# A change to a kernel

A Trainium2 kernel in Tile. Each change is traced through the code before it is run; then its result is given, and at the end why.

## The inputs

From the reference program:

~~~python
D_MODEL = 1024
BATCH = 1
SEQ = 128
DEPTH = 1
DEC_BATCH = 1
DEC_SEQ = 512
PAST_LEN = 256
GRID_W = 64
D_MIX = D_MODEL
D_A = D_MIX // 2
D_B = D_MIX - D_A
H_A = 4
H_B = 4
DV_A = D_A // H_A
DK_A = DV_A // 2
DV_B = D_B // H_B
DK_B = DV_B // 2
R_ALPHA = 16
TAU_GLA = 16.0
CONV_K = 3
CHUNK = 64
D_FF = 4 * D_MODEL
EPS = 1e-6
SPLIT_SIZES = (H_A * DK_A, H_A * DK_A, D_A, D_A, 2 * R_ALPHA,
               H_B * DK_B, H_B * DK_B, D_B, D_B, 4 * H_B)
D_IN = sum(SPLIT_SIZES)
kernel_name = "hybrid_gla_mlstm_diffusion_step"
_drawn_inputs = setup_inputs
def setup_inputs(seed: int = 0) -> dict:
    key = jax.random.key(seed)
    ks = jax.random.split(key, 24)
    f32 = jnp.float32
    def nrm(k, shape, scale):
        return jax.random.normal(k, shape, f32) * scale
    gate_offset = jnp.array([0.0, 3.0, 0.0, 3.0], f32)[None, :, None]
    return {
        "x_prompt": nrm(ks[0], (BATCH, SEQ, D_MODEL), 1.0),
        "x_sample": nrm(ks[1], (DEC_BATCH, DEC_SEQ, D_MODEL), 1.0),
        "c": nrm(ks[2], (DEC_BATCH, D_MODEL), 1.0),
        "state_gla": nrm(ks[3], (DEC_BATCH, DEPTH, 2, H_A, DK_A, DV_A), 0.5),
        "state_mlstm_C": nrm(ks[4], (DEC_BATCH, DEPTH, 2, H_B, DK_B, DV_B), 0.5),
        "state_mlstm_n": jnp.abs(nrm(ks[5], (DEC_BATCH, DEPTH, 2, H_B, DK_B), 0.5)),
        "state_mlstm_m": nrm(ks[6], (DEC_BATCH, DEPTH, 2, H_B), 0.5),
        "c_ctx": nrm(ks[7], (D_MODEL,), 1.0),
        "w_ada": nrm(ks[8], (DEPTH, D_MODEL, 6 * D_MODEL), 0.5 * D_MODEL ** -0.5),
        "b_ada": nrm(ks[9], (DEPTH, 6 * D_MODEL), 0.02),
        "norm1_w": 1.0 + nrm(ks[10], (DEPTH, D_MODEL), 0.02),
        "norm2_w": 1.0 + nrm(ks[11], (DEPTH, D_MODEL), 0.02),
        "w_in": nrm(ks[12], (DEPTH, D_MODEL, D_IN), D_MODEL ** -0.5),
        "w_alpha2": nrm(ks[13], (DEPTH, 2, R_ALPHA, H_A * DK_A), R_ALPHA ** -0.5),
        "b_alpha": nrm(ks[14], (DEPTH, 2, H_A * DK_A), 0.1),
        "b_mgate": gate_offset + nrm(ks[15], (DEPTH, 4, H_B), 0.1),
        "conv_w": nrm(ks[16], (DEPTH, CONV_K, CONV_K, 2 * H_B * DK_B), 1.0 / CONV_K),
        "gnorm_a_w": 1.0 + nrm(ks[17], (DEPTH, D_A), 0.02),
        "gnorm_b_w": 1.0 + nrm(ks[18], (DEPTH, D_B), 0.02),
        "w_out": nrm(ks[19], (DEPTH, D_MIX, D_MODEL), D_MIX ** -0.5),
        "w_ff1": nrm(ks[20], (DEPTH, D_MODEL, D_FF), D_MODEL ** -0.5),
        "w_ff2": nrm(ks[21], (DEPTH, D_FF, D_MODEL), D_FF ** -0.5),
        "final_norm_w": 1.0 + nrm(ks[22], (D_MODEL,), 0.02),
    }
def setup_inputs(seed=0):
    import zlib
    import numpy as np
    out = dict(_drawn_inputs(seed))
    spreads = {}
    factors = {'state_gla': 8.0,
     'state_mlstm_C': 8.0,
     'state_mlstm_n': 21.42,
     'state_mlstm_m': 8.0,
     'norm2_w': 6.131,
     'gnorm_a_w': 32.727,
     'gnorm_b_w': 40.258,
     'final_norm_w': 8.044}
    for name, (base, spread) in spreads.items():
        noise = np.random.default_rng([zlib.crc32(name.encode()), seed]).standard_normal(out[name].shape)
        drawn = base * np.exp(spread * noise) if base else spread * noise
        out[name] = __import__('jax').numpy.asarray(drawn.astype(out[name].dtype))
    for name, factor in factors.items():
        out[name] = (out[name] * factor).astype(out[name].dtype)
    return out
~~~

## The kernel

This version passes the check below. Parts that the changes do not touch are left out, as marked.

~~~python
from contextlib import ExitStack
import numpy as np
import concourse.bacc as bacc
import concourse.bass as bass
import concourse.tile as tile
from concourse import mybir
from concourse._compat import with_exitstack
from concourse.bass_utils import run_bass_kernel_spmd
F32 = mybir.dt.float32
F32R = mybir.dt.float32r
BF16 = mybir.dt.bfloat16
U8 = mybir.dt.uint8
AF = mybir.ActivationFunctionType
ALU = mybir.AluOpType
PSUM = bass.MemoryType.PSUM
P = 128
D = 1024
NT = 5
T = NT * P
DFF = 4096
KT = D // P
EPS = 1e-6
SPANS = ((0, 384), (384, 640))
CONDS = ((0, 0, P), (1, P, T))
GW = 64
AHEAD = 2
ROWS = 8
NEG = -1.0e30
MAIN_SET = "natural_log_exp_and_others"
CB_COND, CB_N1, CB_N2, CB_BAL, CB_CONV, CB_GN, CB_BIG, CB_BFG, CB_M0, CB_BA, CB_FN, CB_SC, CB_W = 0, 256, 264, 272, 276, 312, 320, 321, 322, 323, 371, 379, 381
KB_ID, KB_LM, KB_W = 0, 128, 320
def const_blob():
    k = np.zeros((P, KB_W), np.float32)
    k[:, KB_ID:KB_ID + P] = np.eye(P)
    s32 = (np.arange(P) % 32)[:, None]
    t32 = np.arange(32)[None, :]
    for i, m in enumerate((1, 2, 4, 8, 16)):
        k[:, KB_LM + 32 * i:KB_LM + 32 * (i + 1)] = (s32 // (2 * m) == t32 // (2 * m)) & (s32 // m != t32 // m)
    k[:, KB_LM + 160:KB_LM + 192] = s32 == t32
    return k
@with_exitstack
def hybrid_step(ctx: ExitStack, tc: tile.TileContext, I, O):
# ... lines 43 to 45 left out
    tt = dve.tensor_tensor
    stt = dve.scalar_tensor_tensor
    mm = nc.tensor.matmul
    dramp = ctx.enter_context(tc.tile_pool(name="dramp", bufs=1, space=bass.MemoryType.DRAM))
    const = ctx.enter_context(tc.tile_pool(name="const", bufs=1))
    hp = ctx.enter_context(tc.tile_pool(name="hp", bufs=1))
    stp = ctx.enter_context(tc.tile_pool(name="stp", bufs=2))
    whp = ctx.enter_context(tc.tile_pool(name="whp", bufs=3))
    wlp = ctx.enter_context(tc.tile_pool(name="wlp", bufs=3))
    sm = ctx.enter_context(tc.tile_pool(name="sm", bufs=4))
    pm = ctx.enter_context(tc.tile_pool(name="pm", bufs=3, space=PSUM))
    pxx = ExitStack()
    pools = {"px": pxx.enter_context(tc.tile_pool(name="pxs", bufs=3, space=PSUM, reuse_waits="tile"))}
    def bank(name):
        return pm.tile([P, 512], F32, tag="mm", name=name)
    def xbank(name):
        return pools["px"].tile([P, 512], F32, tag="mx", name=name)
    order = mybir.DependencyInfo(mybir.DependencyClass.NoSync, mybir.DependencyReason.DATA)
    tables = {"set": None, "users": []}
    def behind(late, early):
        tc.add_manual_dep(late, early.name, order, reason="issue order")
    def act(out, in_, func, **kw):
        ins = nc.scalar.activation(out, in_, func, **kw)
        if func in (AF.Exp, AF.Ln, AF.Silu, AF.Sigmoid):
            behind(ins.ins, tables["set"])
            tables["users"].append(ins.ins)
        return ins
    def act_set(name):
        ins = nc.scalar.preload_act_table_set(name).ins
        for u in tables["users"]:
            behind(ins, u)
        tables["set"], tables["users"] = ins, []
    def load(out, src):
        tc.keep_in_program_order(nc.sync.dma_start(out=out, in_=src))
    act_set("silu_and_others")
    cb = const.tile([P, CB_W], F32, name="cb")
    kb = const.tile([P, KB_W], F32, name="kb")
    ident = kb[:, KB_ID:KB_ID + P]
    def split_l(dst, src, hi, eng=None):
        (eng or dve).tensor_tensor(out=dst, in0=src, in1=hi.bitcast(F32), op=ALU.subtract)
    wpools = [(whp, wlp)]
# ... lines 87 to 96 left out
    def fetch():
        src, scale = todo.pop(0)
        st = stp.tile([P, 1024], F32, tag="st", name="st")
# ... lines 100 to 102 left out
        wh = hp_.tile([P, 1024], F32R, tag="wh", name="wh")
        wl = lp_.tile([P, 1024], F32R, tag="wl", name="wl")
# ... lines 105 to 115 left out
    def weights():
        with tc.high_priority():
            while todo and len(ready) <= AHEAD:
                fetch()
        return ready.pop(0)
    def three(out, ah, al, bh, bl, start, stop):
        mm(out, lhsT=ah, rhs=bh, start=start, stop=False)
        mm(out, lhsT=ah, rhs=bl, start=False, stop=False)
        mm(out, lhsT=al, rhs=bh, start=False, stop=stop)
    def rstd(ss, n, width, name):
        v = sm.tile([P, width], F32, tag="rs_v%d" % width, name=name + "_v")
        ts(out=v, in0=ss, scalar1=1.0 / n, scalar2=EPS, op0=ALU.mult, op1=ALU.add)
        r = sm.tile([P, width], F32, tag="rs_r%d" % width, name=name + "_r")
        act(r, v, AF.Ln)
        act(r, r, AF.Exp, scale=-0.5)
        t = sm.tile([P, width], F32, tag="rs_t%d" % width, name=name + "_t")
        tt(out=t, in0=r, in1=r, op=ALU.mult)
        stt(out=t, in0=t, scalar=-0.5, in1=v, op0=ALU.mult, op1=ALU.mult)
        stt(out=r, in0=t, scalar=1.5, in1=r, op0=ALU.add, op1=ALU.mult)
        return r
    def sum_mm(ps, parts, lo, hi, start=True, stop=True):
        for i, a in enumerate(parts):
            mm(ps[:, 0:hi - lo], lhsT=ones, rhs=a[:, lo:hi], start=start and i == 0, stop=stop and i == len(parts) - 1)
    def rstd_all(ps, r, v, t, lo, hi):
        n = hi - lo
        s = slice(lo, hi)
        act(r[:, s], ps[:, 0:n], AF.Ln, scale=1.0 / D, bias=eps)
        ts(out=v[:, s], in0=ps[:, 0:n], scalar1=1.0 / D, scalar2=EPS, op0=ALU.mult, op1=ALU.add)
        act(r[:, s], r[:, s], AF.Exp, scale=-0.5)
        tt(out=t[:, s], in0=r[:, s], in1=r[:, s], op=ALU.mult)
        stt(out=t[:, s], in0=t[:, s], scalar=-0.5, in1=v[:, s], op0=ALU.mult, op1=ALU.mult)
        stt(out=r[:, s], in0=t[:, s], scalar=1.5, in1=r[:, s], op0=ALU.add, op1=ALU.mult)
    eps = const.tile([P, 1], F32, name="eps")
    nc.gpsimd.memset(eps, EPS)
    ones = const.tile([P, P], F32, name="ones")
    nc.gpsimd.memset(ones, 1.0)
    twos = const.tile([P, 32], F32, name="twos")
    nc.gpsimd.memset(twos, 2.0)
    wz = const.tile([P, 512], BF16, name="wz")
    nc.gpsimd.memset(wz, 0.0)
    hH = hp.tile([P, KT, T + 2], F32R, name="hH")
    hL = hp.tile([P, KT, T + 2], F32R, name="hL")
    AB = const.tile([P, 6, KT, 2], F32, name="AB")
    SH1, SC1, G1, SH2, SC2, G2 = range(6)
    sc = const.tile([P, KT, 32], F32, name="sc")
    su = ExitStack()
    sup = su.enter_context(tc.tile_pool(name="sup", bufs=1, reuse_waits="tile"))
    wx = sup.tile([P, KT, 48], F32, name="wx")
    xT = sup.tile([P, KT, T], F32, name="xT")
# ... lines 165 to 170 left out
    wal0 = sup.tile([96, 512], F32, name="wal0")
    wal = const.tile([96, 512], F32R, name="wal")
# ... lines 173 to 175 left out
    b1c = const.tile([P, 2, KT], F32, name="b1c")
# ... lines 177 to 179 left out
    for k in range(KT):
        jk = sup.tile([P, T], F32, tag="jk", bufs=4, name="jk")
# ... lines 182 to 185 left out
    r1 = sup.tile([P, T], F32, name="r1")
    v1 = sup.tile([P, T], F32, name="v1")
    sqt = sup.tile([P, T], F32, name="sqt")
    def modulate(src, k):
        tmp = sup.tile([P, T], F32, tag="mt", bufs=2, name="mt")
        for cnd, lo, hi in CONDS:
            a, b = AB[:, SC1, k, cnd:cnd + 1], AB[:, SH1, k, cnd:cnd + 1]
            stt(out=tmp[:, lo:hi], in0=src[:, lo:hi], scalar=a, in1=r1[:, lo:hi], op0=ALU.mult, op1=ALU.mult)
            act(hH[:, k, lo:hi], tmp[:, lo:hi], AF.Identity, bias=b)
            stt(out=hL[:, k, lo:hi], in0=tmp[:, lo:hi], scalar=b, in1=hH[:, k, lo:hi].bitcast(F32),
                op0=ALU.add, op1=ALU.subtract)
    def ada_mm(pa, rnd, sts, n=512):
        m = 1024 // n
        for i in range(4):
            mm(pa[32 * i:32 * i + 32, 0:n], lhsT=sc[:, 4 * rnd + i, :],
               rhs=sts[i // m][:, n * (i % m):n * (i % m) + n], start=(rnd == 0), stop=(rnd == 1))
    def ada_cols(pa, parts, mr):
        nk = sum(n for _, _, n in parts)
        act(mr, pa[:, 0:P * nk], AF.Copy)
        pt = xbank("adat")
        for i in range(nk):
            mm(pt[:, 2 * i:2 * i + 2], lhsT=mr[:, i * P:(i + 1) * P], rhs=cb[:, CB_SC:CB_SC + 2], start=True, stop=True)
        v = pt[:, 0:2 * nk].rearrange("p (i m) -> p i m", m=2)
        i0 = 0
        for g, k0, n in parts:
            k = slice(k0, k0 + n)
            def bc(ap):
                return ap[:, k].unsqueeze(2).to_broadcast([P, n, 2])
            o = AB[:, g, k, :]
            if g in (SC1, SC2):
                tt(out=o, in0=v[:, i0:i0 + n, :], in1=bc(b1c[:, 0 if g == SC1 else 1, :]), op=ALU.add)
                nw = CB_N1 if g == SC1 else CB_N2
                tt(out=o, in0=o, in1=bc(cb[:, nw:nw + 8]), op=ALU.mult)
            else:
                tt(out=o, in0=v[:, i0:i0 + n, :], in1=bc(cb[:, CB_BA + 8 * g:CB_BA + 8 * g + 8]), op=ALU.add)
            i0 += n
    def feat_banks(name):
        a, b, c_ = bank(name + "a"), bank(name + "b"), bank(name + "c")
        return ((a[:, 0:384], c_[:, 0:256]), (b[:, 0:384], c_[:, 256:512]))
    def feat_flags(k, f, hf):
        return k == 0 and (hf == 0 or f == 0), k == KT - 1 and (hf == 0 or f == 1)
    wxs = sup.tile([P, KT, 112], F32R, name="wxs")
    nc.gpsimd.memset(wxs.bitcast(F32), 0.0)
    b0 = feat_banks("b0")
    bx = [pools["px"].tile([P, 512], F32, tag="bx%d" % i, bufs=1, name="bx%d" % i) for i in range(2)]
    w0 = []
    def ada_first(k):
        sts = []
        for r in range(2):
            st = sup.tile([P, 1024], F32, tag="sta", bufs=8, name="sta")
# ... lines 236 to 241 left out
        if k % 2 == 0:
            q = k // 2
            st0 = sup.tile([P, 512], F32, tag="st0", bufs=2, name="st0")
            s = slice(512 * (q % 2), 512 * (q % 2) + 512)
            load(st0, I["win0"][0, q // 2, :, s])
            if q % 2 == 0:
                w0.append((whp.tile([P, 1024], F32R, tag="wh", name="wh0"),
                           wlp.tile([P, 1024], F32R, tag="wl", name="wl0")))
            act(w0[-1][0][:, s], st0, AF.Copy)
            split_l(w0[-1][1][:, s], st0, w0[-1][0][:, s], nc.gpsimd)
        pa = xbank("ada")
# ... lines 253 to 255 left out
    def ada_first_cols(k, pa):
        ada_cols(pa, ((SH1, k, 1), (SC1, k, 1)), sup.tile([P, 256], F32, tag="mr", bufs=2, name="mr"))
    def first_mm(k):
        wh0, wl0 = w0[k // 4]
        for i, (w, h) in enumerate(((wh0, hH), (wl0, hH), (wh0, hL))):
            for f in range(2):
                o = (k % 4) * 256 + f * P
                for hf, (lo, hi) in enumerate(SPANS):
                    first, last = feat_flags(k, f, hf)
                    mm(b0[f][hf], lhsT=w[:, o:o + P], rhs=h[:, k, lo:hi], start=first and i == 0, stop=last and i == 2)
    def keep_warm(n):
        for i in range(n):
            mm(bx[0], lhsT=wz[:, 0:P], rhs=wz, start=True, stop=True)
    def extra_mm(k):
        for hf, (lo, hi) in enumerate(SPANS):
            for hl in (0, 1) if k == 0 else (1, 0):
                m = 48 if hl else 112
                mm(bx[hf][0:m, 0:hi - lo], lhsT=wxs[:, k, 0:m], rhs=(hH, hL)[hl][:, k, lo:hi],
                   start=k == 0 and not hl, stop=k == KT - 1 and not hl)
    with tc.manual_schedule(engines={mybir.EngineType.PE}):
# ... lines 276 to 280 left out
        for hf, (lo, hi) in enumerate(SPANS):
# ... lines 282 to 324 left out
        first_mm(7)
    def evac_qk(pair, p, both=False):
        for f in range(2):
            for hf, (lo, hi) in enumerate(SPANS):
                o, w = zqk[:, p, 1 - f, lo:hi], 0.125 if f == 0 else 1.0
                if both and hf == 1:
                    ts(out=o, in0=pair[f][hf], scalar1=w, scalar2=None, op0=ALU.mult)
                else:
                    act(o, pair[f][hf], AF.Copy, scale=w)
# ... lines 334 to 339 left out
    keep = keep_st.enter_context(tc.tile_pool(name="keep", bufs=1, side="right", reuse_waits="tile"))
    big = mix.enter_context(tc.tile_pool(name="big", bufs=1, reuse_waits="tile"))
    t2p = mix.enter_context(tc.tile_pool(name="t2p", bufs=8, reuse_waits="tile"))
    def t2(name, n=512, dt=F32):
        return t2p.tile([P, n], dt, tag="t2", name=name)
    zqk = keep.tile([P, 2, 2, T], F32, tag="P1", name="zqk")
    igT = big.tile([P, T], F32, tag="igT", name="igT")
    lfT = big.tile([P, T], F32, tag="lfT", name="lfT")
    for t_ in (igT, lfT):
        nc.gpsimd.memset(t_, 0.0)
    gr = big.tile([48, T], F32, tag="gr", name="gr")
    ras = big.tile([96, T], F32R, tag="E", bufs=3, name="ras")
    for hf, (lo, hi) in enumerate(SPANS):
        n = hi - lo
        act(gr[:, lo:hi], bx[hf][64:112, 0:n], AF.Copy)
        tt(out=gr[:, lo:hi], in0=bx[hf][0:48, 0:n], in1=gr[:, lo:hi], op=ALU.add)
        act(ras[0:32, lo:hi], gr[0:32, lo:hi], AF.Copy)
        act(ras[64:96, lo:hi], gr[0:32, lo:hi], AF.Copy)
        split_l(ras[32:64, lo:hi], gr[0:32, lo:hi], ras[0:32, lo:hi])
    evac_qk(b0, 0, True)
    pxx.close()
    pxx = ctx.enter_context(ExitStack())
    pools["px"] = pxx.enter_context(tc.tile_pool(name="px", bufs=4, space=PSUM, reuse_waits="tile"))
    pools["ada"] = pxx.enter_context(tc.tile_pool(name="pada", bufs=1, space=PSUM, reuse_waits="tile"))
    for z in range(2):
        nc.gpsimd.dma_start(out=igT[32 * z:32 * z + 4, :], in_=gr[32 + 8 * z:36 + 8 * z, :])
        nc.gpsimd.dma_start(out=lfT[32 * z:32 * z + 4, :], in_=gr[36 + 8 * z:40 + 8 * z, :])
    def ada_steps():
        for b in range(4):
            pa = pools["ada"].tile([P, 512], F32, tag="ada", name="ada2")
            for rnd in range(2):
                with tc.high_priority():
                    sts = []
                    for kk in range(2):
                        st = stp.tile([P, 1024], F32, tag="sta", name="sta2")
                        load(st, I["ada"][b, 2 * rnd + kk])
                        sts.append(st)
                    ada_mm(pa, rnd, sts)
                if rnd == 0:
                    yield
            ada_cols(pa, (((G1, SC2)[b // 2], 4 * (b % 2), 4),), t2("mr2"))
            yield
    ada_it = ada_steps()
    def h_part(k, lo, hi):
        return hH[:, k, lo:hi], hL[:, k, lo:hi]
    def proj_feat(name, evac, mixin=False, part=h_part):
        acc = feat_banks(name)
        for kk in range(2):
            wh, wl = weights()
            for f in range(2):
                for hf, (lo, hi) in enumerate(SPANS):
                    for k4 in range(4):
                        k = 4 * kk + k4
                        o = k4 * 256 + f * P
                        bh, bl = part(k, lo, hi)
                        three(acc[f][hf], wh[:, o:o + P], wl[:, o:o + P], bh, bl, *feat_flags(k, f, hf))
            if mixin:
                next(ada_it, None)
        with tc.high_priority():
            evac(acc)
    def proj_half(name, evac, mixin=False):
        acc = [bank(name + "%d" % i) for i in range(3)]
        for kk in range(2):
            wh, wl = weights()
            for c in range(NT):
                o = acc[c // 2][:, 256 * (c % 2):256 * (c % 2) + 256]
                for k4 in range(4):
                    k = 4 * kk + k4
                    s = slice(256 * k4, 256 * k4 + 256)
                    three(o, hH[:, k, c * P:(c + 1) * P], hL[:, k, c * P:(c + 1) * P], wh[:, s], wl[:, s],
                          k == 0 and c % 2 == 0, k == KT - 1 and (c % 2 == 1 or c == NT - 1))
            if mixin:
                next(ada_it, None)
        with tc.high_priority():
            for i in range(3):
                n = 2 if i < 2 else 1
                evac(2 * i, n, acc[i][:, 0:256 * n].rearrange("p (c v) -> p c v", v=256))
    def proj_tok(dst, mixin=False, halves=(0, 1)):
        for hf in halves:
            proj_half("pt",
                      lambda c, n, a: act(dst[:, c:c + n, 256 * hf:256 * hf + 256], a, AF.Copy), mixin)
    rm = big.tile([P, T], F32, tag="rm", name="rm")
    nc.gpsimd.memset(rm, 1.0)
    nc.gpsimd.memset(rm.rearrange("p (c t) -> p c t", t=P)[:, :, 0:1], 0.0)
    lmask = const.tile([P, 6, 32], U8, name="lmask")
    dve.tensor_copy(lmask, kb[:, KB_LM:KB_LM + 192].rearrange("p (i t) -> p i t", t=32))
    bg = keep.tile([P, 2, 2, T], F32, tag="P3", name="bg")
    SA = big.tile([P, NT, 4, P], F32, tag="P4", name="SA")
    va = keep.tile([P, NT, 512], F32, tag="P2", name="va")
    def etile(name, dt=F32):
        return big.tile([P, 2, T], dt, tag="E", bufs=3, name=name)
    def chunks(ap):
        return ap.rearrange("p (c t) -> p c t", t=P)
    ebl = const.tile([P, 4, NT], F32, name="ebl")
# ... lines 434 to 446 left out
        tt(out=bg[:, p], in0=bg[:, p], in1=ua, op=ALU.subtract)
    proj_feat("b1", lambda acc: evac_qk(acc, 1), True)
# ... lines 449 to 459 left out
        tt(out=e1[:, 0, :], in0=e1[:, 0, :], in1=Q0, op=ALU.mult)
        x1 = etile("x1")[:, 0, :]
        x1v, kv, qv = (a.rearrange("p (n j) -> p n j", j=2) for a in (x1, K0, e1[:, 0, :]))
        tt(out=x1v, in0=kv[:, :, ::-1], in1=qv, op=ALU.mult)
# ... lines 464 to 478 left out
    def diag_scores(Kx, Qx, name):
        out = []
        for h2 in range(2):
            ps = xbank(name)
            r = slice(64 * h2, 64 * h2 + 64)
            for c in range(NT):
                for b in range(4):
                    s = slice(c * P + 32 * b, c * P + 32 * b + 32)
                    mm(ps[32 * b:32 * b + 32, c * 32:c * 32 + 32], lhsT=Kx[r, s], rhs=Qx[r, s],
                       start=True, stop=True)
            out.append(ps[:, 0:160].rearrange("p (c t) -> p c t", t=32))
        return out
    def merge(p, i, ps):
        for h2 in range(2):
            dve.copy_predicated(sds[p][:, h2], lmask[:, i:i + 1, :].to_broadcast([P, NT, 32]), ps[h2])
    def level(p, m):
        e = etile("e%d" % m)
        n = T // (2 * m)
        def halves(ap):
            return ap.rearrange("p (n h m) -> p n h m", h=2, m=m)
        fv, bv, ek, eq = halves(bg[:, p, 0, :]), halves(bg[:, p, 1, :]), halves(e[:, 0, :]), halves(e[:, 1, :])
        rf = fv[:, :, 0, m - 1:m].to_broadcast([P, n, m])
        rb = bv[:, :, 1, 0:1].to_broadcast([P, n, m])
        tt(out=ek[:, :, 0, :], in0=rf, in1=fv[:, :, 0, :], op=ALU.subtract)
        tt(out=ek[:, :, 1, :], in0=rb, in1=bv[:, :, 1, :], op=ALU.subtract)
        tt(out=eq[:, :, 0, :], in0=bv[:, :, 0, :], in1=rb, op=ALU.subtract)
        tt(out=eq[:, :, 1, :], in0=fv[:, :, 1, :], in1=rf, op=ALU.subtract)
        act(e, e, AF.Exp, scale=1.0 / 16.0)
        tt(out=e, in0=e, in1=zqk[:, p], op=ALU.mult)
# ... lines 508 to 558 left out
        tt(out=e, in0=e, in1=zqk[:, p, 0:1, :].to_broadcast([P, 2, T]), op=ALU.mult)
# ... lines 560 to 565 left out
    proj_tok(va, True)
    def stile(name):
        return big.tile([P, 4, 129], F32, tag="S", bufs=4, name=name)
    def step_chunks(j):
        return (0, 0) if j < 0 else (1 + j, 4 - j)
    S = [None] + [stile("S%d" % c) for c in range(1, NT)]
# ... lines 572 to 601 left out
    def head_norm(views, ss_name):
        ss = sm.tile([P, 4], F32, tag="hss", name=ss_name)
        jk = t2("hjk")
        for h in range(4):
            act(jk[:, h * P:(h + 1) * P], views[h], AF.Square, accum_out=ss[:, h:h + 1])
        return rstd(ss, P, 4, ss_name)
    def gla_out(c):
        po = [xbank("oa%d" % i) for i in range(2)]
        tk = slice(c * P, (c + 1) * P)
        for p in range(2):
            o = [t_[:, p * P:(p + 1) * P] for t_ in po]
            for h2 in range(2):
                h = 2 * p + h2
                mm(o[h2], lhsT=SA[:, c, h, :], rhs=va[:, c, h * P:(h + 1) * P], start=True, stop=(c == 0))
                if c > 0:
                    mm(o[h2], lhsT=bg[:, p, h2, tk], rhs=S[c][:, h, 0:P], start=False, stop=True)
        return [po[h % 2][:, (h // 2) * P:(h // 2 + 1) * P] for h in range(4)]
# ... lines 619 to 623 left out
    gdr = dramp.tile([2, 2, 4, T], F32, name="gdr")
    R = slice(0, 36)
    er = etile("er")
    lx = er[:, 0, :]
    FT = er[:, 1, :]
# ... lines 629 to 637 left out
    tt(out=lfT[R], in0=lfT[R], in1=lx[R], op=ALU.subtract)
# ... lines 639 to 641 left out
        def dirv(ap, lo, hi):
            return ap[r, lo:hi] if z == 0 else ap[r, lo:hi][:, ::-1]
# ... lines 644 to 652 left out
    mp = const.tile([P, NT], F32, name="mp")
# ... lines 654 to 662 left out
    tt(out=igT[R], in0=igT[R], in1=FT[R], op=ALU.subtract)
    tt(out=FT[R], in0=FT[R], in1=mT[R], op=ALU.subtract)
    tt(out=chunks(lfT[R]), in0=chunks(FT[R]), in1=mp[R].unsqueeze(2).to_broadcast([36, NT, P]), op=ALU.add)
# ... lines 666 to 670 left out
        tt(out=chunks(t4[64 + 32 * z:64 + 32 * z + 4]), in0=chunks(igT[r]),
           in1=chunks(FT[r])[:, :, col:col + 1].to_broadcast([4, NT, P]), op=ALU.add)
# ... lines 673 to 684 left out
    cin = big.tile([P, 4, T], F32, tag="P5", name="cin")
    cout = big.tile([P, 4, T], F32, tag="P4", name="cout")
    for fh in range(2):
        def evac_c(acc):
            for f in range(2):
                for hf, (lo, hi) in enumerate(SPANS):
                    act(cin[:, 2 * fh + f, lo:hi], acc[f][hf], AF.Copy)
        proj_feat("cf", evac_c, False)
    for f in range(4):
        def wtap(dy, dx):
            i = CB_CONV + 9 * f + 3 * (dy + 1) + dx + 1
            return cb[:, i:i + 1]
        act(cout[:, f, :], cin[:, f, :], AF.Copy, scale=wtap(0, 0))
        iv = cin[:, f, P:T].rearrange("p (y x) -> p y x", x=GW)
        ov = cout[:, f, P:T].rearrange("p (y x) -> p y x", x=GW)
# ... lines 700 to 703 left out
        for dy in (-1, 0, 1):
            for dx in (-1, 0, 1):
# ... lines 706 to 708 left out
                x0, x1 = max(0, -dx), GW - max(0, dx)
                stt(out=ov[:, y0:y1, x0:x1], in0=iv[:, y0 + dy:y1 + dy, x0 + dx:x1 + dx], scalar=wtap(dy, dx),
                    in1=ov[:, y0:y1, x0:x1], op0=ALU.mult, op1=ALU.add)
    act_set("silu_and_others")
    act(cout, cout, AF.Silu)
    act_set(MAIN_SET)
    ts(out=cout[:, 0:2, :], in0=cout[:, 0:2, :], scalar1=0.125, scalar2=None, op0=ALU.mult)
    vb = keep.tile([P, NT, 4, 129], F32, tag="P6", name="vb")
    nc.gpsimd.memset(vb[:, :, :, P:P + 1], 1.0)
    for hf in range(2):
        def evac_v(c, n, a):
            for i in range(n):
                act(vb[:, c + i, 2 * hf:2 * hf + 2, 0:P], a[:, i, :].rearrange("p (h v) -> p h v", v=P), AF.Copy)
        proj_half("vb", evac_v, True)
    pt4 = xbank("pt4")
    for c in range(NT):
        nc.tensor.transpose(pt4[:, c * 100:(c + 1) * 100], t4[0:100, c * P:(c + 1) * P], ident[0:100, 0:100])
    ew = const.tile([P, NT, 100], F32, name="ew")
# ... lines 727 to 730 left out
    acol = const.tile([P, NT, 36], F32, name="acol")
    act(acol, pta[:, 0:180].rearrange("p (c w) -> p c w", w=36), AF.Copy)
    qw = big.tile([P, 2, 2, 512], F32, tag="P5", name="qw")
    abl = const.tile([P, 2, 2, 4], F32, name="abl")
# ... lines 735 to 740 left out
    C = [stile("C0")]
    nc.scalar.dma_start(out=C[0], in_=I["smls"])
    def mls_update(j):
        cs = step_chunks(j)
        pk = xbank("ktb")
        for z in range(2):
            for p in range(2):
                nc.tensor.transpose(pk[:, (2 * z + p) * P:(2 * z + p + 1) * P],
                                    cout[:, 2 + p, cs[z] * P:(cs[z] + 1) * P], ident)
        kt = t2("ktb")
        for z in range(2):
            s_ = slice(256 * z, 256 * z + 256)
            tt(out=kt[:, s_].rearrange("p (h d) -> p h d", d=64), in0=pk[:, s_].rearrange("p (h d) -> p h d", d=64),
               in1=ew[:, cs[z], 64 + 32 * z:68 + 32 * z].unsqueeze(2).to_broadcast([P, 4, 64]), op=ALU.mult)
        dst = stile("C%d" % (j + 1)) if j >= 0 else t2("cp", 516).rearrange("p (i v) -> p i v", v=129)
        for z in range(2):
            pu = xbank("upb")
            for p in range(2):
                for h2 in range(2):
                    h = 2 * p + h2
                    mm(pu[64 * h2:64 * h2 + 64, p * 129:p * 129 + 129],
                       lhsT=kt[:, 256 * z + 64 * h:256 * z + 64 * h + 64], rhs=vb[:, cs[z], h, :],
                       start=True, stop=True)
            if j < 0:
                act(dst[:, 2 * z:2 * z + 2, :], pu[:, 0:258].rearrange("p (a v) -> p a v", v=129), AF.Copy)
            else:
                for p in range(2):
                    stt(out=dst[:, 2 * z + p, :], in0=C[j][:, 2 * z + p, :],
                        scalar=abl[:, z, p, cs[z] - 1:cs[z]], in1=pu[:, p * 129:p * 129 + 129],
                        op0=ALU.mult, op1=ALU.add)
        if j < 0:
            nc.scalar.dma_start(out=O["out_3"], in_=dst)
        else:
            C.append(dst)
    for j in range(-1, 3):
        mls_update(j)
    for _ in ada_it:
        pass
    zga = keep.tile([P, NT, 512], F32, tag="P1", name="zga")
    pxx.close()
    pxx = ExitStack()
    psc = pxx.enter_context(tc.tile_pool(name="psc", bufs=2, space=PSUM, reuse_waits="tile"))
    pno = pxx.enter_context(tc.tile_pool(name="pno", bufs=3, space=PSUM, reuse_waits="tile"))
    zob = keep.tile([P, NT, 512], F32, tag="P3", name="zob")
    def mls_scores(c):
# ... lines 786 to 800 left out
        pq = [psc.tile([P, 512], F32, tag="sc", name="pq") for h2 in range(2)]
# ... lines 802 to 810 left out
    def mls_out(c, sbs):
        nb = etile("nb").rearrange("p z t -> p (z t)")[:, 0:1032].rearrange("p (z h v) -> p z h v", z=2, v=129)
        rows = [slice(0, 64), slice(64, P)]
        for z in range(2):
            pn = [pno.tile([P, 512], F32, tag="pn", name="pn") for h2 in range(2)]
# ... lines 816 to 826 left out
        den = sm.tile([P, 2, 4], F32, tag="den", name="den")
        dv = nb[:, :, :, P]
        stt(out=den, in0=dv, scalar=-1.0, in1=dv, op0=ALU.mult, op1=ALU.max)
        tt(out=den, in0=den, in1=ew[:, c, 0:64].rearrange("p (z w) -> p z w", w=32)[:, :, 0:4], op=ALU.max)
        dve.reciprocal(den, den)
        tt(out=nb[:, :, :, 0:P], in0=nb[:, :, :, 0:P], in1=den.unsqueeze(3).to_broadcast([P, 2, 4, P]), op=ALU.mult)
        hs = t2("hs")
        tt(out=hs.rearrange("p (h v) -> p h v", v=P), in0=nb[:, 0, :, 0:P], in1=nb[:, 1, :, 0:P], op=ALU.add)
        return hs
    sq = [mls_scores(0), mls_scores(1)]
    for c in range(NT):
# ... lines 838 to 841 left out
        for h in range(4):
            s = slice(h * P, (h + 1) * P)
            ts(out=vb[:, c, h, 0:P], in0=hs[:, s], scalar1=r[:, h:h + 1], scalar2=None, op0=ALU.mult)
    proj_tok(zga, halves=(0, 1))
    def ob_half(hf):
        s = slice(256 * hf, 256 * hf + 256)
        proj_half("ob", lambda c, n, a: act(zob[:, c:c + n, s], a, AF.Sigmoid if hf else AF.Copy))
    ob_half(0)
    pxx.close()
    pools["px"] = ctx.enter_context(tc.tile_pool(name="px2", bufs=5, space=PSUM, reuse_waits="tile"))
    mix.close()
    ffp = ctx.enter_context(tc.tile_pool(name="ffp", bufs=1, reuse_waits="tile"))
    xr = ffp.tile([P, KT, T], F32, name="xr")
    for k in range(KT):
        nc.scalar.dma_start(out=xr[:, k, :], in_=I["xT"][k])
    opst = ctx.enter_context(ExitStack())
    opp = opst.enter_context(tc.tile_pool(name="opp", bufs=1, reuse_waits="tile"))
    va4 = va.rearrange("p c (h v) -> p c h v", v=P)
    zga4 = zga.rearrange("p c (h v) -> p c h v", v=P)
    zob4 = zob.rearrange("p c (h v) -> p c h v", v=P)
    outs = [tuple(opp.tile([P, 4, T], F32R, name="oa" + n) for n in "HL")]
    def gate_out(src, gate, out, c, h0, n):
        v = src[:, c, h0:h0 + n, 0:P]
        tt(out=v, in0=v, in1=gate[:, c, h0:h0 + n], op=ALU.mult)
        pt = xbank("oT")
        for i in range(n):
            nc.tensor.transpose(pt[:, i * P:(i + 1) * P], v[:, i, :], ident)
        t_ = pt[:, 0:P * n].rearrange("p (i t) -> p i t", t=P)
        oh_, ol_ = (o[:, h0:h0 + n, c * P:(c + 1) * P] for o in out)
        act(oh_, t_, AF.Copy)
        split_l(ol_, t_, oh_)
    def silu_rows(cr):
        nc.scalar.dma_start(out=cr[:, 0:2, :], in_=I["crep"])
        for n in range(2):
            act(cr[:, 2, :], cr[:, n, :], AF.Sigmoid)
            nc.gpsimd.tensor_tensor(out=cr[:, n, :], in0=cr[:, n, :], in1=cr[:, 2, :], op=ALU.mult)
        return cr
    def ada_dot(g, ft):
        st = stp.tile([P, 1024], F32, tag="sta", name="stg")
        nc.gpsimd.dma_start(out=st, in_=I["adag"][0 if g == SH2 else 1, ft])
        for n in range(2):
            a = AB[:, g, ft, n:n + 1]
            stt(out=cr[:, 2, :], in0=st, scalar=1.0, in1=cr[:, n, :], op0=ALU.mult, op1=ALU.mult, accum_out=a)
            tt(out=a, in0=a, in1=cb[:, CB_BA + 8 * g + ft:CB_BA + 8 * g + ft + 1], op=ALU.add)
    act_set("silu_and_others")
    for c in range(NT):
        act(zga[:, c], zga[:, c], AF.Silu)
        gate_out(va4, zga4, outs[0], c, 0, 4)
    act_set("sigmoid_and_others")
    outs.append(tuple(keep.tile([P, 4, T], F32R, tag=t, name="ob" + t) for t in ("P2", "P1")))
    for hf in range(2):
        s = slice(256 * hf, 256 * hf + 256)
        if hf or False:
            ob_half(hf)
        for c in range(NT):
            if hf == 0:
                act(zob[:, c, s], zob[:, c, s], AF.Sigmoid)
            gate_out(vb, zob4, outs[1], c, 2 * hf, 2)
    cr = silu_rows(opp.tile([P, 3, 1024], F32, name="cr"))
    act_set(MAIN_SET)
    def o_part(k, lo, hi):
        return tuple(t_[:, k % 4, lo:hi] for t_ in outs[k // 4])
    def pieces(lo, hi):
        return [(c, max(a, lo), min(b, hi)) for c, a, b in CONDS if max(a, lo) < min(b, hi)]
    sq2 = ffp.tile([P, T], F32, name="sq2")
    def square_add(acc, src, k, lo, hi):
        if k == 0:
            act(acc[:, lo:hi], src[:, lo:hi], AF.Square)
        else:
            jk = ffp.tile([P, T], F32, tag="u", bufs=2, name="jk2")
            act(jk[:, lo:hi], src[:, lo:hi], AF.Square)
            tt(out=acc[:, lo:hi], in0=acc[:, lo:hi], in1=jk[:, lo:hi], op=ALU.add)
    for k in range(KT):
        ada_dot(SH2, k)
        dve.tensor_copy(hH[:, k, T:T + 2], AB[:, SH2, k, :])
        split_l(hL[:, k, T:T + 2], AB[:, SH2, k, :], hH[:, k, T:T + 2])
    for b in range(4):
        def evac_o(acc):
            for f in range(2):
                k = 2 * b + f
                for hf, (lo, hi) in enumerate(SPANS):
                    for c, p0, p1 in pieces(lo, hi):
                        stt(out=xr[:, k, p0:p1], in0=acc[f][hf][:, p0 - lo:p1 - lo], scalar=AB[:, G1, k, c:c + 1],
                            in1=xr[:, k, p0:p1], op0=ALU.mult, op1=ALU.add)
# ... lines 926 to 934 left out
    r2 = ffp.tile([P, T], F32, name="r2")
    v2 = ffp.tile([P, T], F32, name="v2")
    for lo, hi in SPANS:
# ... lines 938 to 942 left out
    ff = ctx.enter_context(tc.tile_pool(name="ff", bufs=1, reuse_waits="tile"))
    whp2 = ctx.enter_context(tc.tile_pool(name="whp2", bufs=2, reuse_waits="tile"))
    wlp2 = ctx.enter_context(tc.tile_pool(name="wlp2", bufs=2, reuse_waits="tile"))
    wpools[:] = [(whp, wlp), (whp2, wlp2)] * 2 + [(whp, wlp)]
    FSP = ((0, 384), (384, T + 2))
    def ff1(g):
        gh = ff.tile([P, 4, T], F32R, tag="gh", bufs=2, name="gh")
        gl = ff.tile([P, 4, T], F32R, tag="gl", bufs=2, name="gl")
        for f in range(4):
            wh, wl = weights()
            u = ffp.tile([P, T], F32, tag="u", bufs=2, name="u")
            ub = sm.tile([P, 2], F32, tag="ub", name="ub")
            pss = []
            for hf, (lo, hi) in enumerate(FSP):
                ps = (xbank if g == 0 and f % 2 else bank)("ff1")
                for k in range(KT):
                    three(ps[:, 0:hi - lo], wh[:, k * P:(k + 1) * P], wl[:, k * P:(k + 1) * P],
                          hH[:, k, lo:hi], hL[:, k, lo:hi], k == 0, k == KT - 1)
                h_ = min(hi, T)
                tt(out=u[:, lo:h_], in0=ps[:, 0:h_ - lo], in1=r2[:, lo:h_], op=ALU.mult)
                if hf == 1:
                    dve.tensor_copy(ub, ps[:, T - lo:T + 2 - lo])
            for c, p0, p1 in CONDS:
                act(u[:, p0:p1], u[:, p0:p1], AF.Relu, bias=ub[:, c:c + 1])
            act(u, u, AF.Square)
            act(gh[:, f, :], u, AF.Copy)
            split_l(gl[:, f, :], u, gh[:, f, :])
        return gh, gl
    cr = ff.tile([P, KT, T], F32, tag="y", name="cr").rearrange("p k t -> p (k t)")[:, 0:3072]
    act_set("sigmoid_and_others")
    cr = silu_rows(cr.rearrange("p (i k) -> p i k", k=1024))
    act_set(MAIN_SET)
    def ff2(g, gh, gl, spans, evac):
        w = [weights() for i in range(4)]
        for lo, hi in spans:
            for ft in range(KT):
                wh, wl = w[ft // 2]
                for l2, h2 in ((l, h) for l, h in SPANS if lo <= l and h <= hi):
                    ps = xbank("ff2")
                    for k in range(4):
                        o = k * 256 + (ft % 2) * P
                        three(ps[:, 0:h2 - l2], wh[:, o:o + P], wl[:, o:o + P], gh[:, k, l2:h2], gl[:, k, l2:h2],
                              k == 0, k == 3)
                    evac(ft, l2, h2, ps)
    def acc_y(g):
        def ev(ft, lo, hi, ps):
            if g == 0:
                act(y[:, ft, lo:hi], ps[:, 0:hi - lo], AF.Copy)
            else:
                tt(out=y[:, ft, lo:hi], in0=ps[:, 0:hi - lo], in1=y[:, ft, lo:hi], op=ALU.add)
        return ev
    prev = None
    for g in range(8):
        cur = ff1(g)
        if g == 0:
            for ft in range(KT):
                ada_dot(G2, ft)
            y = ff.tile([P, KT, T], F32, tag="y", name="y")
        if prev is not None:
            ff2(g - 1, *prev, ((0, T),), acc_y(g - 1))
        prev = cur
    for ft in range(KT):
# ... lines 1005 to 1007 left out
    def last(ft, lo, hi, ps):
# ... lines 1009 to 1014 left out
        jk = ffp.tile([P, T], F32, tag="u", bufs=2, name="jk3")
# ... lines 1016 to 1031 left out
def lay_out(x_prompt, x_sample, c, state_gla, state_mlstm_C, state_mlstm_n, state_mlstm_m, c_ctx, w_ada, b_ada,
# ... lines 1033 to 1035 left out
    def col(v):
        return np.asarray(v, f).reshape(-1, P).T
# ... lines 1038 to 1040 left out
    cb = np.zeros((P, CB_W), f)
# ... lines 1042 to 1059 left out
    wa = np.asarray(w_ada, f).reshape(D, 6 * D)
# ... lines 1061 to 1063 left out
    for n in range(2):
        cb[n::32, CB_SC + n] = 1.0
    a["ada0"] = np.ascontiguousarray(wa[:, 0:2 * D].reshape(2, 4, P, 2, 8, P).transpose(4, 0, 2, 1, 3, 5)).reshape(8, 2, P, 1024)
    cols = [slice(i * D, i * D + D) for i in range(6)]
    wg = np.concatenate([wa[:, cols[2]], wa[:, cols[4]]], axis=1)
    a["ada"] = np.ascontiguousarray(wg.reshape(4, 2, P, 4, 512).transpose(3, 0, 2, 1, 4)).reshape(4, 4, P, 1024)
    a["adag"] = np.stack([np.ascontiguousarray(wa[:, cols[i]].T).reshape(KT, P, 1024) for i in (3, 5)])
    a["crep"] = np.tile(np.stack([np.asarray(c_ctx, f).reshape(D), np.asarray(c, f).reshape(D)]), (P, 1, 1))
    wi = np.asarray(w_in, f).reshape(D, -1)
    halves = [np.concatenate([wi[:, o + P * p:o + P * p + P] for o in (0, 256)], axis=1) for p in range(2)]
    a["win0"] = np.ascontiguousarray(np.stack(halves).reshape(2, 2, 4, P, 256).transpose(0, 1, 3, 2, 4)).reshape(2, 2, P, 1024)
    halves = [wi[:, 1568 + 256 * i:1568 + 256 * i + 256] for i in range(2)]
    a["winc"] = np.ascontiguousarray(np.stack(halves).reshape(2, 2, 4, P, 256).transpose(0, 1, 3, 2, 4)).reshape(2, 2, P, 1024)
# ... lines 1077 to 1083 left out
    a["walpha"] = np.tile(wal.reshape(32, 512), (3, 1))
# ... lines 1085 to 1096 left out
OUTS = {"out_y": (KT, P, T), "out_2": (P, 512), "out_3": (P, 4, 129), "out_5": (2, 4)}
def kernel(**inputs):
    arrays = lay_out(**inputs)
    nc = bacc.Bacc("TRN2", target_bir_lowering=False, num_devices=1)
    I = {n: nc.dram_tensor("in_%s_dram" % n, v.shape, mybir.dt.from_np(v.dtype), kind="ExternalInput").ap()
         for n, v in arrays.items()}
    O = {n: nc.dram_tensor("%s_dram" % n, s, F32, kind="ExternalOutput").ap() for n, s in OUTS.items()}
# ... lines 1104 to 1115 left out
~~~

## The check

Each version is built for the chip and then run in the instruction-level simulator with its race detector on. The run must end, and the outputs must be finite and agree with the reference within bounds. A version can fail by a data race, a semaphore race, a deadlock, NaN or inf, wrong values, a read of memory that it has not written, or a refusal by the build. The simulator fills memory that was never written with NaN and refuses most reads of bytes that still belong to an earlier tile. Tile gives a tile its slot at its first write; tiles of one tag take their slots in the order in which the code first writes them, while other ready work may be reordered; a deadlock over slots is found when the kernel is built.

## Change 1, to the kernel above

~~~diff
--- before.py
+++ after.py
@@ -343,46 +343,46 @@
     def t2(name, n=512, dt=F32):
         return t2p.tile([P, n], dt, tag="t2", name=name)
     zqk = keep.tile([P, 2, 2, T], F32, tag="P1", name="zqk")
-    igT = big.tile([P, T], F32, tag="igT", name="igT")
-    lfT = big.tile([P, T], F32, tag="lfT", name="lfT")
+    gts = keep.tile([P, 4, T], F32, tag="P6", name="gts")
+    igT, lfT, rm, gr = (gts[:, i, :] for i in range(4))
     for t_ in (igT, lfT):
         nc.gpsimd.memset(t_, 0.0)
-    gr = big.tile([48, T], F32, tag="gr", name="gr")
     ras = big.tile([96, T], F32R, tag="E", bufs=3, name="ras")
     for hf, (lo, hi) in enumerate(SPANS):
         n = hi - lo
-        act(gr[:, lo:hi], bx[hf][64:112, 0:n], AF.Copy)
-        tt(out=gr[:, lo:hi], in0=bx[hf][0:48, 0:n], in1=gr[:, lo:hi], op=ALU.add)
+        act(gr[0:48, lo:hi], bx[hf][64:112, 0:n], AF.Copy)
+        tt(out=gr[0:48, lo:hi], in0=bx[hf][0:48, 0:n], in1=gr[0:48, lo:hi], op=ALU.add)
         act(ras[0:32, lo:hi], gr[0:32, lo:hi], AF.Copy)
         act(ras[64:96, lo:hi], gr[0:32, lo:hi], AF.Copy)
         split_l(ras[32:64, lo:hi], gr[0:32, lo:hi], ras[0:32, lo:hi])
     evac_qk(b0, 0, True)
     pxx.close()
     pxx = ctx.enter_context(ExitStack())
-    pools["px"] = pxx.enter_context(tc.tile_pool(name="px", bufs=4, space=PSUM, reuse_waits="tile"))
-    pools["ada"] = pxx.enter_context(tc.tile_pool(name="pada", bufs=1, space=PSUM, reuse_waits="tile"))
+    pools["px"] = pxx.enter_context(tc.tile_pool(name="px", bufs=5, space=PSUM, reuse_waits="tile"))
     for z in range(2):
         nc.gpsimd.dma_start(out=igT[32 * z:32 * z + 4, :], in_=gr[32 + 8 * z:36 + 8 * z, :])
         nc.gpsimd.dma_start(out=lfT[32 * z:32 * z + 4, :], in_=gr[36 + 8 * z:40 + 8 * z, :])
-    def ada_steps():
-        for b in range(4):
-            pa = pools["ada"].tile([P, 512], F32, tag="ada", name="ada2")
-            for rnd in range(2):
-                with tc.high_priority():
-                    sts = []
-                    for kk in range(2):
-                        st = stp.tile([P, 1024], F32, tag="sta", name="sta2")
-                        load(st, I["ada"][b, 2 * rnd + kk])
-                        sts.append(st)
-                    ada_mm(pa, rnd, sts)
-                if rnd == 0:
-                    yield
-            ada_cols(pa, (((G1, SC2)[b // 2], 4 * (b % 2), 4),), t2("mr2"))
-            yield
-    ada_it = ada_steps()
+    spool = [big, 3]
+    DOTS = (G1, SC2, SH2, G2)
+    def silu_rows(cr, tmp):
+        nc.scalar.dma_start(out=cr, in_=I["crep"])
+        for n in range(2):
+            act(tmp, cr[:, n, :], AF.Sigmoid)
+            nc.gpsimd.tensor_tensor(out=cr[:, n, :], in0=cr[:, n, :], in1=tmp, op=ALU.mult)
+    def ada_dot(cr, junk, g, ft):
+        st = spool[0].tile([P, 1024], F32, tag="sta", bufs=spool[1], name="stg")
+        nc.gpsimd.dma_start(out=st, in_=I["adag"][DOTS.index(g), ft])
+        for n in range(2):
+            a = AB[:, g, ft, n:n + 1]
+            stt(out=junk, in0=st, scalar=1.0, in1=cr[:, n, :], op0=ALU.mult, op1=ALU.mult, accum_out=a)
+            if g == SC2:
+                tt(out=a, in0=a, in1=b1c[:, 1, ft:ft + 1], op=ALU.add)
+                tt(out=a, in0=a, in1=cb[:, CB_N2 + ft:CB_N2 + ft + 1], op=ALU.mult)
+            else:
+                tt(out=a, in0=a, in1=cb[:, CB_BA + 8 * g + ft:CB_BA + 8 * g + ft + 1], op=ALU.add)
     def h_part(k, lo, hi):
         return hH[:, k, lo:hi], hL[:, k, lo:hi]
-    def proj_feat(name, evac, mixin=False, part=h_part):
+    def proj_feat(name, evac, part=h_part):
         acc = feat_banks(name)
         for kk in range(2):
             wh, wl = weights()
@@ -393,11 +393,9 @@
                         o = k4 * 256 + f * P
                         bh, bl = part(k, lo, hi)
                         three(acc[f][hf], wh[:, o:o + P], wl[:, o:o + P], bh, bl, *feat_flags(k, f, hf))
-            if mixin:
-                next(ada_it, None)
         with tc.high_priority():
             evac(acc)
-    def proj_half(name, evac, mixin=False):
+    def proj_half(name, evac):
         acc = [bank(name + "%d" % i) for i in range(3)]
         for kk in range(2):
             wh, wl = weights()
@@ -408,17 +406,14 @@
                     s = slice(256 * k4, 256 * k4 + 256)
                     three(o, hH[:, k, c * P:(c + 1) * P], hL[:, k, c * P:(c + 1) * P], wh[:, s], wl[:, s],
                           k == 0 and c % 2 == 0, k == KT - 1 and (c % 2 == 1 or c == NT - 1))
-            if mixin:
-                next(ada_it, None)
         with tc.high_priority():
             for i in range(3):
                 n = 2 if i < 2 else 1
                 evac(2 * i, n, acc[i][:, 0:256 * n].rearrange("p (c v) -> p c v", v=256))
-    def proj_tok(dst, mixin=False, halves=(0, 1)):
+    def proj_tok(dst, halves=(0, 1)):
         for hf in halves:
             proj_half("pt",
-                      lambda c, n, a: act(dst[:, c:c + n, 256 * hf:256 * hf + 256], a, AF.Copy), mixin)
-    rm = big.tile([P, T], F32, tag="rm", name="rm")
+                      lambda c, n, a: act(dst[:, c:c + n, 256 * hf:256 * hf + 256], a, AF.Copy))
     nc.gpsimd.memset(rm, 1.0)
     nc.gpsimd.memset(rm.rearrange("p (c t) -> p c t", t=P)[:, :, 0:1], 0.0)
     lmask = const.tile([P, 6, 32], U8, name="lmask")
@@ -445,7 +440,7 @@
         act(ua, ua, AF.Exp, scale=-1.0)
         act(ua, ua, AF.Ln, bias=1.0)
         tt(out=bg[:, p], in0=bg[:, p], in1=ua, op=ALU.subtract)
-    proj_feat("b1", lambda acc: evac_qk(acc, 1), True)
+    proj_feat("b1", lambda acc: evac_qk(acc, 1))
     sds = []
     for p in range(2):
         K0, Q0 = zqk[:, p, 0, :], zqk[:, p, 1, :]
@@ -563,7 +558,7 @@
         for z in range(2):
             for h2, r in enumerate(half):
                 tt(out=bg[half[z], p, h2, P:T], in0=eb[r, z], in1=zqk[r, p, 1, P:T], op=ALU.mult)
-    proj_tok(va, True)
+    proj_tok(va)
     def stile(name):
         return big.tile([P, 4, 129], F32, tag="S", bufs=4, name=name)
     def step_chunks(j):
@@ -689,7 +684,9 @@
             for f in range(2):
                 for hf, (lo, hi) in enumerate(SPANS):
                     act(cin[:, 2 * fh + f, lo:hi], acc[f][hf], AF.Copy)
-        proj_feat("cf", evac_c, False)
+        proj_feat("cf", evac_c)
+    crm = big.tile([P, 2, 1024], F32, tag="cr", name="crm")
+    nc.scalar.dma_start(out=crm, in_=I["crep"])
     for f in range(4):
         def wtap(dy, dx):
             i = CB_CONV + 9 * f + 3 * (dy + 1) + dx + 1
@@ -711,15 +708,16 @@
                     in1=ov[:, y0:y1, x0:x1], op0=ALU.mult, op1=ALU.add)
     act_set("silu_and_others")
     act(cout, cout, AF.Silu)
+    act(crm, crm, AF.Silu)
     act_set(MAIN_SET)
     ts(out=cout[:, 0:2, :], in0=cout[:, 0:2, :], scalar1=0.125, scalar2=None, op0=ALU.mult)
-    vb = keep.tile([P, NT, 4, 129], F32, tag="P6", name="vb")
+    vb = keep.tile([P, NT, 4, 129], F32, tag="P1", name="vb")
     nc.gpsimd.memset(vb[:, :, :, P:P + 1], 1.0)
     for hf in range(2):
         def evac_v(c, n, a):
             for i in range(n):
                 act(vb[:, c + i, 2 * hf:2 * hf + 2, 0:P], a[:, i, :].rearrange("p (h v) -> p h v", v=P), AF.Copy)
-        proj_half("vb", evac_v, True)
+        proj_half("vb", evac_v)
     pt4 = xbank("pt4")
     for c in range(NT):
         nc.tensor.transpose(pt4[:, c * 100:(c + 1) * 100], t4[0:100, c * P:(c + 1) * P], ident[0:100, 0:100])
@@ -774,9 +772,7 @@
             C.append(dst)
     for j in range(-1, 3):
         mls_update(j)
-    for _ in ada_it:
-        pass
-    zga = keep.tile([P, NT, 512], F32, tag="P1", name="zga")
+    zga = keep.tile([P, NT, 512], F32, tag="P6", name="zga")
     pxx.close()
     pxx = ExitStack()
     psc = pxx.enter_context(tc.tile_pool(name="psc", bufs=2, space=PSUM, reuse_waits="tile"))
@@ -843,6 +839,9 @@
             s = slice(h * P, (h + 1) * P)
             ts(out=vb[:, c, h, 0:P], in0=hs[:, s], scalar1=r[:, h:h + 1], scalar2=None, op0=ALU.mult)
     proj_tok(zga, halves=(0, 1))
+    for g in (G1, SC2):
+        for ft in range(KT):
+            ada_dot(crm, big.tile([P, 1024], BF16, tag="dj", name="dj"), g, ft)
     def ob_half(hf):
         s = slice(256 * hf, 256 * hf + 256)
         proj_half("ob", lambda c, n, a: act(zob[:, c:c + n, s], a, AF.Sigmoid if hf else AF.Copy))
@@ -854,6 +853,7 @@
     xr = ffp.tile([P, KT, T], F32, name="xr")
     for k in range(KT):
         nc.scalar.dma_start(out=xr[:, k, :], in_=I["xT"][k])
+    spool[:] = [ffp, 2]
     opst = ctx.enter_context(ExitStack())
     opp = opst.enter_context(tc.tile_pool(name="opp", bufs=1, reuse_waits="tile"))
     va4 = va.rearrange("p c (h v) -> p c h v", v=P)
@@ -870,25 +870,12 @@
         oh_, ol_ = (o[:, h0:h0 + n, c * P:(c + 1) * P] for o in out)
         act(oh_, t_, AF.Copy)
         split_l(ol_, t_, oh_)
-    def silu_rows(cr):
-        nc.scalar.dma_start(out=cr[:, 0:2, :], in_=I["crep"])
-        for n in range(2):
-            act(cr[:, 2, :], cr[:, n, :], AF.Sigmoid)
-            nc.gpsimd.tensor_tensor(out=cr[:, n, :], in0=cr[:, n, :], in1=cr[:, 2, :], op=ALU.mult)
-        return cr
-    def ada_dot(g, ft):
-        st = stp.tile([P, 1024], F32, tag="sta", name="stg")
-        nc.gpsimd.dma_start(out=st, in_=I["adag"][0 if g == SH2 else 1, ft])
-        for n in range(2):
-            a = AB[:, g, ft, n:n + 1]
-            stt(out=cr[:, 2, :], in0=st, scalar=1.0, in1=cr[:, n, :], op0=ALU.mult, op1=ALU.mult, accum_out=a)
-            tt(out=a, in0=a, in1=cb[:, CB_BA + 8 * g + ft:CB_BA + 8 * g + ft + 1], op=ALU.add)
     act_set("silu_and_others")
     for c in range(NT):
         act(zga[:, c], zga[:, c], AF.Silu)
         gate_out(va4, zga4, outs[0], c, 0, 4)
     act_set("sigmoid_and_others")
-    outs.append(tuple(keep.tile([P, 4, T], F32R, tag=t, name="ob" + t) for t in ("P2", "P1")))
+    outs.append(tuple(keep.tile([P, 4, T], F32R, tag=t, name="ob" + t) for t in ("P2", "P6")))
     for hf in range(2):
         s = slice(256 * hf, 256 * hf + 256)
         if hf or False:
@@ -897,7 +884,8 @@
             if hf == 0:
                 act(zob[:, c, s], zob[:, c, s], AF.Sigmoid)
             gate_out(vb, zob4, outs[1], c, 2 * hf, 2)
-    cr = silu_rows(opp.tile([P, 3, 1024], F32, name="cr"))
+    cr = opp.tile([P, 3, 1024], F32, name="cr")
+    silu_rows(cr[:, 0:2, :], cr[:, 2, :])
     act_set(MAIN_SET)
     def o_part(k, lo, hi):
         return tuple(t_[:, k % 4, lo:hi] for t_ in outs[k // 4])
@@ -912,7 +900,7 @@
             act(jk[:, lo:hi], src[:, lo:hi], AF.Square)
             tt(out=acc[:, lo:hi], in0=acc[:, lo:hi], in1=jk[:, lo:hi], op=ALU.add)
     for k in range(KT):
-        ada_dot(SH2, k)
+        ada_dot(cr, cr[:, 2, :], SH2, k)
         dve.tensor_copy(hH[:, k, T:T + 2], AB[:, SH2, k, :])
         split_l(hL[:, k, T:T + 2], AB[:, SH2, k, :], hH[:, k, T:T + 2])
     for b in range(4):
@@ -970,7 +958,8 @@
         return gh, gl
     cr = ff.tile([P, KT, T], F32, tag="y", name="cr").rearrange("p k t -> p (k t)")[:, 0:3072]
     act_set("sigmoid_and_others")
-    cr = silu_rows(cr.rearrange("p (i k) -> p i k", k=1024))
+    cr = cr.rearrange("p (i k) -> p i k", k=1024)
+    silu_rows(cr[:, 0:2, :], cr[:, 2, :])
     act_set(MAIN_SET)
     def ff2(g, gh, gl, spans, evac):
         w = [weights() for i in range(4)]
@@ -996,7 +985,7 @@
         cur = ff1(g)
         if g == 0:
             for ft in range(KT):
-                ada_dot(G2, ft)
+                ada_dot(cr, cr[:, 2, :], G2, ft)
             y = ff.tile([P, KT, T], F32, tag="y", name="y")
         if prev is not None:
             ff2(g - 1, *prev, ((0, T),), acc_y(g - 1))
@@ -1065,9 +1054,7 @@
         cb[n::32, CB_SC + n] = 1.0
     a["ada0"] = np.ascontiguousarray(wa[:, 0:2 * D].reshape(2, 4, P, 2, 8, P).transpose(4, 0, 2, 1, 3, 5)).reshape(8, 2, P, 1024)
     cols = [slice(i * D, i * D + D) for i in range(6)]
-    wg = np.concatenate([wa[:, cols[2]], wa[:, cols[4]]], axis=1)
-    a["ada"] = np.ascontiguousarray(wg.reshape(4, 2, P, 4, 512).transpose(3, 0, 2, 1, 4)).reshape(4, 4, P, 1024)
-    a["adag"] = np.stack([np.ascontiguousarray(wa[:, cols[i]].T).reshape(KT, P, 1024) for i in (3, 5)])
+    a["adag"] = np.stack([np.ascontiguousarray(wa[:, cols[i]].T).reshape(KT, P, 1024) for i in (2, 4, 3, 5)])
     a["crep"] = np.tile(np.stack([np.asarray(c_ctx, f).reshape(D), np.asarray(c, f).reshape(D)]), (P, 1, 1))
     wi = np.asarray(w_in, f).reshape(D, -1)
     halves = [np.concatenate([wi[:, o + P * p:o + P * p + P] for o in (0, 256)], axis=1) for p in range(2)]
~~~

### Trace

1. Hunks in order.
 - `gts` `[P, 4, T]` in `keep` tag P6 replaces four `big` tiles (igT, lfT, rm, gr). The `gr` operands become `gr[0:48, ...]`.
 - `px` goes from 4 to 5 banks; `pada` (1 bank) and `ada_steps` go away.
 - `silu_rows` and `ada_dot` move up, with staging from `spool` and a junk operand.
 - `mixin` leaves `proj_feat`, `proj_half` and `proj_tok`.
 - `crm` `[P, 2, 1024]` in `big` tag "cr" is loaded from `crep`, then put through Silu.
 - `vb` moves P6→P1, `zga` P1→P6, the second `ob` tile P1→P6.
 - 16 `ada_dot` calls for G1 and SC2 follow `proj_tok(zga)`, with BF16 junk "dj".
 - `spool` becomes `[ffp, 2]`; the late SH2 and G2 calls pass `cr` explicitly.
 - On the host, `ada` goes and `adag` grows to four blocks.

2. PSUM. `pm` has 3 banks. Before the change: 3 + 4 + 1 = 8; after: 3 + 5 = 8. The next phase has psc 2 + pno 3 + pm 3 = 8, then px2 5 + 3. The only user of `pools["ada"]` was `ada_steps`, which is removed. `ada_cols` remains for `ada_first_cols` and draws from `xbank`. The banks balance.

3. Views of `gts`. `gts[:, i, :]` keeps partitions in dim 0 and gives contiguous rows of 640 floats. Does any read meet unwritten bytes? igT and lfT get a full `memset(t_, 0.0)`; rm gets `memset(rm, 1.0)` before its zero columns. gr rows 0 to 47 are written by `act(gr[0:48, lo:hi], bx[hf][64:112, 0:n], AF.Copy)` over both spans. The printed reads are rows 0:32, then 32 + 8z to 40 + 8z: z=0 reads 32–39, z=1 reads 40–47. All written first. Rows 48 and above stay unwritten, but no printed line reads them.

4. P6 lifetime: gts, then zga, then ob. `igT[R]`, `lfT[R]` and the `t4` lines all stand before `proj_tok(zga, halves=(0, 1))`, zga's first write. The second ob tile is first written in `gate_out(vb, zob4, outs[1], ...)`, after the five `gate_out(va4, zga4, ...)` calls that end zga. Nothing printed reads an igT or rm view after zga begins. Each release therefore precedes the next first write.

5. P1 lifetime: zqk, then vb. vb's first write is `nc.gpsimd.memset(vb[:, :, :, P:P + 1], 1.0)`. The printed zqk readers, ending with `zqk[r, p, 1, P:T]` in the GLA preparation, precede it. Lines 727–730, 735–740 and mls_scores are left out; the printed mLSTM operands include cout, vb and ew, and none is zqk. The old ob tile that would have needed P1 is now in P6, so no circular wait over slots appears.

6. `keep` bytes: vb is 5·4·129·4 = 10320, now in P1; P6 holds 4·640·4 = 10240. The pool total stays the same with the larger size moved from one tag to the other. P6 is now occupied early, but P1 from the same pool was already occupied there by zqk.

7. Space in `big`. Removed: 4 × 2560 = 10240. Added: sta 3 × 4096 = 12288, cr 8192, dj 2048, together 22528. `stp` loses its sta tag, 2 × 4096 = 8192. Net growth is 22528 − 10240 − 8192 = 4096. Printed sum, rounded to 32 B: const about 11168, hH and hL 41088, stp 8192, wh and wl 24576, sm about 768, keep 41056, big 15360 (E) + 10240 (P4) + 10240 (P5) + 8320 (S) + 22528, t2p 8 × 2080 = 16640. That gives 210176, against 208 KiB = 212992, which the Trainium skill's SBUF page names as about the usable size. Margin: about 2,650 bytes before left-out tiles. Names such as sds, t4 and mT have left-out allocations; each could sit in t2 or E without growth, or add bytes. The total cannot be formed, so this stays a risk and not a finding.

8. Late space: ffp gains sta 2 × 4096 = 8192, exactly what stp lost. Neutral for the opp and ff phases.

9. Dot indexing. `SH1, SC1, G1, SH2, SC2, G2 = range(6)`; DOTS = (G1, SC2, SH2, G2) = (2, 4, 3, 5), and the host stacks `(2, 4, 3, 5)`. First call: g=2, ft=0 loads block 0, rows 0–127 of the transposed gate columns. A middle call: g=4, ft=3 loads block 1, features 384–511. Last of all: g=5, ft=7 loads block 3. `crep` has shape (128, 2, 1024) and matches crm. n=0 is c_ctx, matching CONDS cond 0.

10. Bias terms. For G1: `cb[:, CB_BA + 8 * g + ft ...]`, 323 + 16 to 323 + 23, the columns the old else branch used. For SC2: add `b1c[:, 1, ft:ft + 1]`, then multiply by `CB_N2 + ft`; the old branch did the same with b1c index 1 and CB_N2. The values correspond.

11. BF16 junk: does it lower the sum? `out=junk` is BF16, while `accum_out=a` is an F32 column of AB. The Trainium skill's VectorE page says compute is FP32 internally, and its ScalarE-style accumulator question does not arise since the sum goes out through its own fp32 write. No later line reads dj. Whether the simulator sums before the output cast is not stated, so a small rounding risk remains; 1024 independent roundings would largely average out.

12. Silu of crm: written by `nc.scalar.dma_start(out=crm, in_=I["crep"])`, then `act(crm, crm, AF.Silu)` between `act_set("silu_and_others")` and `act_set(MAIN_SET)`. Func Silu is in `act`'s tracked list, so the table order holds. crm lives in big until `mix.close()`, which follows the G1 and SC2 dots.

13. Staging rotation: 16 stg tiles over three slots; call 3 needs slot 0, freed by call 0's two `stt` reads. dj has one slot; writers and releases are all on DVE. From call 3 on, the GpSimd DMA's wait for its slot is on earlier DVE work. AB's accumulator write followed by `tt(out=a, in0=a, ...)` is same-engine read-after-write that Tile tracks. The operands start at partition 0, so quadrants agree.

14. Signatures: printed calls `proj_feat("cf", evac_c)`, `proj_tok(va)` and `proj_half("vb", evac_v)` fit. The out-projection call in lines 926–934 is left out. Consumers of G1 (`evac_o`) come after the dots. In the late calls `silu_rows(cr[:, 0:2, :], cr[:, 2, :])` writes the same slices as before, and cr remains bound.

15. Forecast: no certain fault follows from the printed lines. The riskiest new access is zga over gts in P6, closed by all printed gts reads standing before `proj_tok(zga, halves=(0, 1))`. The main residue is the narrow space sum of step 7, then the BF16 junk. A pass is the likelier end.

Verdict before the run: it passes the check (chance of passing: 75 in 100).

### Result

The version passed the check.

## Why change 1 passed

A near version deadlocked:

~~~text
DeadlockException: Deadlock detected!
Tile obP1_3717 (needed by I-3724, InstTensorTensor from kernel.py::85) is waiting for a slot of tag 'P1' of pool 'keep' (bufs=1); all of that tag's slots are held by vb_2393.
Tile oT_3904 (needed by I-3905, InstMatmult from kernel.py::866) is waiting for a slot of tag 'mx' of pool 'px2' (bufs=5); all of that tag's slots are held by oT_3720, oT_3727, oT_3734, oT_3741, oT_3748.
Tile woa_4146 (needed by I-4161, InstMatmult from kernel.py::122) is waiting for a slot of tag 'mm' of pool 'pm' (bufs=3); all of that tag's slots are held by woa_4005, wob_4006, woc_4007.
[cut]
~~~

From that version to this one (the hunks that bear on the fault; 17 others are left out):

~~~diff
--- before.py
+++ after.py
@@ -887,5 +876,5 @@
         gate_out(va4, zga4, outs[0], c, 0, 4)
     act_set("sigmoid_and_others")
-    outs.append(tuple(keep.tile([P, 4, T], F32R, tag=t, name="ob" + t) for t in ("P2", "P1")))
+    outs.append(tuple(keep.tile([P, 4, T], F32R, tag=t, name="ob" + t) for t in ("P2", "P6")))
     for hf in range(2):
         s = slice(256 * hf, 256 * hf + 256)
~~~

The weak place is `gate_out(vb, zob4, outs[1], c, 2 * hf, 2)`, which writes two new tiles while it reads `vb`. `vb` now holds P1 of `keep`, so neither output may take P1. This version names the tags `("P2", "P6")`. P2 held `va` and P6 held `zga`, and both are last used in the earlier `gate_out(va4, zga4, outs[0], c, 0, 4)` loop, so both slots can be released before the `vb` loop.

The near version already had `vb` in P1 but kept `("P2", "P1")`. Its message says obP1_3717, needed by an InstTensorTensor that is likely the first `split_l`, waits for P1 held by vb_2393. `vb` cannot be released before all ten `gate_out` calls, 5 chunks × 2 halves, have read it. Each call needs one `oT` bank, held until its `split_l` has read it. The five banks named in the message are likely the first half's, and oT_3904 likely belongs to the second half, which closes the cycle. The waiting `woa` tile likely follows from it.

The rule comes from the message: with `bufs=1` a tag's next tile waits for its holder's release. In the kernel before the change, `vb` sat in P6 and P1 held `zga`, finished by then, so P1 was free for that output.

On a chip. No chip run of this version is shown, and a pass in the simulator leaves that open.

The trace in hindsight. Step 5 decided it: "The old ob tile that would have needed P1 is now in P6", with step 4 showing that `zga` ends before P6 is reused. Step 15 names `zga` over `gts` as the riskiest access; the near run shows that the output's tag was the sharper one.

The recount of step 7 gives 210176 bytes and a margin of about 2,650, as written. The pass settles that the build finds room. Step 11's averaging of BF16 roundings was a guess; the pass settles the accuracy for the check's inputs only. Step 5 also rested on left-out lines for late readers of `zqk`.

To carry over. When a tile moves to another tag with `bufs=1`, check each later tile of that tag: if its first write comes in a loop that still reads the moved tile, and the later trips' reads of it need banks that stay held until that write, the build deadlocks.
